# A change to a kernel

A Trainium2 kernel in raw Bass. Each change is traced through the code before it is run; then its result is given, and at the end why.

## The inputs

From the reference program:

~~~python
D_MODEL = 1024
BATCH = 1
SEQ = 512
DEPTH = 2
CHUNK = 64
N_EVEN = (DEPTH + 1) // 2
N_ODD = DEPTH // 2
GLA_HEADS = 4
GLA_DK = 64
GLA_DV = 128
GLA_GATE_RANK = 16
GLA_TAU = 16.0
SWA_Q_HEADS = 8
SWA_KV_HEADS = 2
SWA_HEAD_DIM = 64
SWA_WINDOW = 128
SWA_WINDOW_CHUNKS = SWA_WINDOW // CHUNK
ROPE_THETA = 10000.0
GDN_HEADS = 8
GDN_DK = 128
GDN_DV = 128
CONV_K = 4
CONV_CH = 2 * GDN_HEADS * GDN_DK + GDN_HEADS * GDN_DV
D_FF = ((8 * D_MODEL + 3 * 256 - 1) // (3 * 256)) * 256
ALPHA = (2 * DEPTH) ** 0.25
BETA_INIT = (8 * DEPTH) ** -0.25
LN_EPS = 1e-5
RMS_EPS = 1e-6
EVEN_WIDTHS = (GLA_HEADS * GLA_DK, GLA_HEADS * GLA_DK, GLA_HEADS * GLA_DV, GLA_GATE_RANK,
               GLA_HEADS * GLA_DV, SWA_Q_HEADS * SWA_HEAD_DIM, SWA_KV_HEADS * SWA_HEAD_DIM,
               SWA_KV_HEADS * SWA_HEAD_DIM)
EVEN_IN = sum(EVEN_WIDTHS)
EVEN_MIX = GLA_HEADS * GLA_DV + SWA_Q_HEADS * SWA_HEAD_DIM
ODD_WIDTHS = (CONV_CH, GDN_HEADS, GDN_HEADS, GDN_HEADS * GDN_DV)
def setup_inputs(seed: int = 0) -> dict:
    key = jax.random.key(seed)
    ks = jax.random.split(key, 24)
    f32 = jnp.float32
    nrm = lambda kk, shape, scale: jax.random.normal(kk, shape, f32) * scale
    dt0 = jnp.exp(jax.random.uniform(ks[10], (N_ODD, GDN_HEADS), f32, math.log(1e-3), math.log(1e-1)))
    return {
        'x': nrm(ks[0], (BATCH, SEQ, D_MODEL), 1.0),
        'ev_w_in': nrm(ks[1], (N_EVEN, D_MODEL, EVEN_IN), D_MODEL ** -0.5),
        'ev_gla_w_a2': nrm(ks[2], (N_EVEN, GLA_GATE_RANK, GLA_HEADS * GLA_DK), GLA_GATE_RANK ** -0.5),
        'ev_gla_b_a': nrm(ks[3], (N_EVEN, GLA_HEADS * GLA_DK), 0.1),
        'ev_gla_norm_g': 1.0 + nrm(ks[4], (N_EVEN, GLA_HEADS * GLA_DV), 0.02),
        'ev_swa_sinks': nrm(ks[5], (N_EVEN, SWA_Q_HEADS), 1.0),
        'ev_w_out': nrm(ks[6], (N_EVEN, EVEN_MIX, D_MODEL), BETA_INIT * EVEN_MIX ** -0.5),
        'od_w_in': nrm(ks[7], (N_ODD, D_MODEL, ODD_IN), D_MODEL ** -0.5),
        'od_conv_w': nrm(ks[8], (N_ODD, CONV_K, CONV_CH), CONV_K ** -0.5),
        'od_a_log': jnp.log(jax.random.uniform(ks[9], (N_ODD, GDN_HEADS), f32, 1.0, 16.0)),
        'od_dt_bias': dt0 + jnp.log(-jnp.expm1(-dt0)),
        'od_norm_g': 1.0 + nrm(ks[11], (N_ODD, GDN_DV), 0.02),
        'od_w_out': nrm(ks[12], (N_ODD, ODD_MIX, D_MODEL), BETA_INIT * ODD_MIX ** -0.5),
        'ffn_w_gate': nrm(ks[13], (DEPTH, D_MODEL, D_FF), D_MODEL ** -0.5),
        'ffn_w_up': nrm(ks[14], (DEPTH, D_MODEL, D_FF), D_MODEL ** -0.5),
        'ffn_w_down': nrm(ks[15], (DEPTH, D_FF, D_MODEL), BETA_INIT * D_FF ** -0.5),
        'ln1_g': 1.0 + nrm(ks[16], (DEPTH, D_MODEL), 0.02),
        'ln1_b': nrm(ks[17], (DEPTH, D_MODEL), 0.02),
        'ln2_g': 1.0 + nrm(ks[18], (DEPTH, D_MODEL), 0.02),
        'ln2_b': nrm(ks[19], (DEPTH, D_MODEL), 0.02),
    }
def setup_inputs(seed=0):
    import zlib
    import numpy as np
    out = dict(_drawn_inputs(seed))
    spreads = {}
    factors = {'ev_gla_w_a2': 3.332,
     'ev_gla_b_a': 8.0,
     'ev_gla_norm_g': 8.0,
     'ev_swa_sinks': 8.0,
     'od_norm_g': 67.017}
    for name, (base, spread) in spreads.items():
        noise = np.random.default_rng([zlib.crc32(name.encode()), seed]).standard_normal(out[name].shape)
        drawn = base * np.exp(spread * noise) if base else spread * noise
        out[name] = jnp.asarray(drawn.astype(out[name].dtype))
    for name, factor in factors.items():
        out[name] = (out[name] * factor).astype(out[name].dtype)
    return out
~~~

## The kernel

This version passes the check below. Parts that the changes do not touch are left out, as marked.

~~~python
from contextlib import ExitStack
import numpy as np
import concourse.bass as bass
from concourse import mybir
F32 = mybir.dt.float32
F32R = mybir.dt.float32r
I32 = mybir.dt.int32
ALU = mybir.AluOpType
ACT = mybir.ActivationFunctionType
AX = mybir.AxisListType.X
P = 128
D = 1024
SEQ = 512
NT = SEQ // P
KD = D // P
# ... lines 16 to 71 left out
def weight_plan(A):
    blocks = []
    def add(name, w, k0, nk, c0, width):
        view = w[k0 * P:(k0 + nk) * P, c0:c0 + width].rearrange("(k p) n -> p k n", p=P)
        blocks.append((name, k0, nk, width, view))
    def add_tm(name, w, kt, c0, width):
        k0 = 0
        while k0 < kt:
            nk = (kt - k0) % 4 or 4
            add(name, w, k0, nk, c0, width)
            k0 += nk
# ... lines 83 to 97 left out
    for half in range(2):
        add_tm(("mix", 0, half), A["ev_w_out"][0], KD, half * 512, 512)
# ... lines 100 to 105 left out
    for half in range(2):
        add_tm(("mix", 1, half), A["od_w_out"][0], KD, half * 512, 512)
# ... lines 108 to 114 left out
FILLERS = {(0, -1): ("og", 0, 0), (0, 0): ("og", 0, 1), (0, 1): ("og", 0, 2), (0, 2): ("og", 0, 3),
           (1, 1): ("og", 1, 0), (1, 3): ("og", 1, 1), (2, 1): ("og", 1, 2), (2, 3): ("og", 1, 3),
           (3, 1): ("mix", 1, 0, 0), (3, 3): ("mix", 1, 0, 1)}
TAIL_FILLERS = {0: [("mix", 0, 0, 0), ("mix", 0, 0, 1)], 1: [("mix", 1, 0, 2)]}
FILLED = set(FILLERS.values()) | set(TAIL_FILLERS[0]) | set(TAIL_FILLERS[1])
OG_ORDER = [FILLERS[k] for k in sorted(FILLERS) if FILLERS[k][0] == "og"]
def unit_plan():
# ... lines 122 to 141 left out
    u += [("mix", 0, half, t) for half in range(2) for t in tiles if ("mix", 0, half, t) not in FILLED]
    ln(1)
    ffn(0)
    ln(2)
    for i, n in enumerate(CONV_ORDER):
        u.append(("conv", n))
        if i == 1:
            u.append(("ba_fm",))
        if i == 2:
            u.append(("ba",))
        if i == DECAY_AT:
            u.append(("decay",))
        if i == ROWS32_AT:
            u += [("dr32", 0), ("dr32", 1)]
        if i == GRAM_FROM:
            u += [("gr32", 0), ("gr32", 1)]
        if i == QGRAM_FROM:
            u += [("qg32", 0), ("qg32", 1)]
    for t in tiles:
        def filler(place):
            return [FILLERS[t, place]] if (t, place) in FILLERS else []
        def both(*names):
            return [(name, t, hg) for name in names for hg in range(2)]
        gram = [("gram", t, 32), ("gram", t, 64)]
        m1, ds = [("m1", t, 32)], [("ds", t, 32)]
        if t == 0:
# ... lines 168 to 176 stand in the diff
    u += [("mix", 1, half, t) for half in range(2) for t in tiles if ("mix", 1, half, t) not in FILLED]
    ln(3)
    ffn(1)
    held = {(name, j): 6 + j for name in ("gr32", "qg32") for j in range(2)}
    uses, slots, turn, ring = [0] * 8, {}, 0, list(range(8))
    for key in u:
        if key == ("conv", CONV_ORDER[0]):
            ring, turn = list(range(6)), 0
        elif key == ("conv", CONV_ORDER[BLOCKS_AT]):
            ring, turn = list(range(4)), 0
        elif key == FILLERS[0, -1]:
            ring, turn = [0, 1, 2, 3, 6, 7, 4, 5], 0
        if key in held:
            b = held[key]
        else:
            b = ring[turn % len(ring)]
            turn += 1
        slots[key] = (b, uses[b])
        uses[b] += 1
    return slots
def trunk_kernel(nc, A, out):
    blocks = weight_plan(A)
    NB = len(blocks)
    slot = unit_plan()
    first_block = {}
    for b, blk in enumerate(blocks):
        first_block.setdefault(blk[0], b)
    ctx = ExitStack()
    with ctx:
# ... lines 206 to 328 left out
        banks = [ctx.enter_context(nc.psum_tensor(f"bank{i}", [P, 512], F32)) for i in range(8)]
# ... lines 330 to 346 left out
        def bank(key):
            return banks[slot[key][0]]
# ... lines 349 to 373 left out
        for b, (name, k0, nk, width, _) in enumerate(blocks):
# ... lines 375 to 408 left out
        def by_head(key, p0, n, width):
            return bank(key)[p0:p0 + n, 0:GDN_H * width].rearrange("p (h c) -> p h c", h=GDN_H)
        SPLIT_IN = {("og", 1): 0, ("mix", 1, 0): 2}
# ... lines 412 to 415 left out
        def _(sp):
            def load_block(b):
                name, k0, nk, width, view = blocks[b]
# ... lines 419 to 464 left out
            load_until(first_block[("mix", 1, 0)])
# ... lines 466 to 470 left out
            def load_blocks(t):
                if t:
                    sp.wait_ge(s["blocks_spread"], t)
                    full(sp, ("ds", t - 1, 32))
# ... lines 475 to 479 left out
            load_until(first_block[("mix", 1, 1)])
# ... lines 481 to 496 left out
        def _(pool):
# ... lines 498 to 521 left out
            def gate_times_norm(place, t):
                name = FILLERS.get((t, place))
                if name is not None and name[0] == "og":
                    taken(pool, name)
                    gs = gate_s[:, name[2], name[1] * 512:(name[1] + 1) * 512].rearrange("p (h n) -> p h n", h=4)
                    pool.tensor_tensor(gs, gs, onorm_row[:, :].unsqueeze(1).broadcast_to([P, 4, P]), ALU.mult)\
                        .then_inc(s["gate_ready"], 1)
# ... lines 529 to 535 left out
            def prepare(t):
                if t == 0:
                    full(pool, ("dr32", 1))
                for hg in range(2):
                    hs = hsl[hg]
                    pool.tensor_tensor(GU[:, hs, :], o_upto[:, :].unsqueeze(1).broadcast_to([P, 4, P]),
                                       gdec[:, t, hs].unsqueeze(2).broadcast_to([P, 4, P]), ALU.mult)\
                        .then_inc(s["gu_ready"], 1)
            def spread_blocks(t):
                pool.wait_ge(s["blocks_landed"], 64 * (t + 1))
                if t:
                    full(pool, ("u", t - 1, 1))
                own = o_own[:, :].unsqueeze(1).unsqueeze(3).broadcast_to([P, GDN_H, P // SB, SB])
                pool.tensor_tensor(SS[:, :, :].rearrange("p h (q c) -> p h q c", c=SB),
                                   blocks_in[:, :, 1, :].unsqueeze(2).broadcast_to([P, GDN_H, P // SB, SB]), own,
                                   ALU.mult).then_inc(s["blocks_spread"], 1)
            def delta_rule():
                pool.wait_ge(consts, 16 * (N_CONST + N_CONST_ODD))
                pool.wait_ge(s["x_affine"], 4 * NT)
                prepare(0)
                for t in range(NT):
                    for hg in range(2):
                        taken(pool, ("drow", t, hg))
                        pool.tensor_tensor(GT[:, hsl[hg], :], GU[:, hsl[hg], :],
                                           o_negt[:, :].unsqueeze(1).broadcast_to([P, 4, P]), ALU.add)\
                            .then_inc(s["gt_arg"], 1)
                    for place in range(-1, 1):
# ... lines 563 to 582 stand in the diff
                            split_lo(first_block[name] + 1)
                gate_output(NT - 1)
            for b in range(2, NB):
                if first_block[("og", 1)] <= b < first_block[("mix", 1, 1)]:
                    continue
                split_lo(b)
                if b == first_block[("gr",)] + 1:
                    for t in range(NT):
                        taken(pool, ("gr", t))
                        pool.tensor_tensor(g_r[:, t, :], g_r[:, t, :], g_norm[:, :], ALU.mult)\
                            .then_inc(s["gr_ready"], 1)
                if b in turned:
                    low_parts(turned[b])
                    if turned[b] == 2:
                        pool.wait_ge(s["ba_hi_ready"], 1)
                        pool.tensor_tensor(ba_lo[:, :, :], ba_raw[:, :, :], ba_hi[:, :, :].bitcast(F32), ALU.subtract)\
                            .then_inc(s["ba_lo_ready"], 1)
                if b in affine:
                    i, t = affine[b]
                    n = 2 * (NT * (i - 1) + t)
                    full(pool, ("xT", i, KD - 1))
                    pool.wait_ge(s["ln_landed"], 32 * i)
                    pool.tensor_tensor(x_tm[:, t, :], x_tm[:, t, :], ln_rows[:, 0, :], ALU.mult)\
                        .then_inc(s["x_affine"], 1)
                    pool.wait_ge(s["x_affine"], n + 1)
                    pool.tensor_tensor(x_tm[:, t, :], x_tm[:, t, :], ln_rows[:, 1, :], ALU.add)\
                        .then_inc(s["x_affine"], 1)
# ... lines 610 to 612 left out
        def _(act):
# ... lines 614 to 619 left out
            def split_to(b):
                while split[0] <= min(b, NB - 1):
                    i = split[0]
                    act.wait_ge(w_landed[i % 2], 16 * (i // 2 + i % 2))
                    if i >= 2:
                        act.wait_ge(*block_end[i - 2])
                        low_weights_all(act, i - 2)
                    for c in pieces(i):
                        act.activation(w_hi[:, i % 2, c], w_raw[:, i % 2, c], ACT.Copy).then_inc(w_hi_ready, 1)
                    split[0] += 1
# ... lines 630 to 643 left out
            def ffn(layer):
                for f in range(0, KF, 2):
                    b = first_block[("gate", layer, f)]
                    split_to(b + 1)
                    for j in range(2):
# ... lines 649 to 651 left out
                        take(act.activation(f_ab[:, j, :], bank(("gate", layer, f + j))[:, :], ACT.Silu),
                             ("gate", layer, f + j))
                    split_to(b + 2)
# ... lines 655 to 657 left out
                    split_to(b + 3)
            def fm4(key):
                return bank(key)[:, :].rearrange("p (k n) -> p k n", k=4)
# ... lines 661 to 674 left out
            split_to(1)
            for k in range(5, KD):
                round_first(k)
            split_to(first_block[("gq",)])
            act.wait_ge(zeroed, 8)
            for t in range(NT):
                full(act, ("skv", t))
                act.activation(s_v[:, t, :], bank(("skv", t))[:, KVH * HD:2 * KVH * HD], ACT.Copy)\
# ... lines 683 to 686 left out
            split_to(first_block[("gk",)])
            for n in range(2):
                full(act, ("gq", n))
                take(act.activation(g_q[:, n, :], bank(("gq", n))[:, :], ACT.Copy, scale=GDK ** -0.5), ("gq", n))
            split_to(first_block[("ga",)])
            for n in range(2):
                full(act, ("gk", n))
                take(act.activation(g_k[:, n, :], bank(("gk", n))[:, :], ACT.Copy), ("gk", n))
            split_to(first_block[("gv",)])
            full(act, ("ga",))
            take(act.activation(g_ga[:, :], bank(("ga",))[0:GRANK, :], ACT.Copy), ("ga",))
            split_to(first_block[("gv",)] + 1)
# ... lines 699 to 712 left out
            split_to(first_block[("gr",)])
            for t in range(NT):
                full(act, ("gv", t))
                take(act.activation(g_v[:, t, :], bank(("gv", t))[:, :], ACT.Copy), ("gv", t))
            split_to(first_block[("gr",)] + 1)
            for t in range(NT):
                full(act, ("kd", t))
                take(act.activation(g_kdt[:, :, :], bank(("kd", t))[:, 0:2 * P].rearrange("p (k n) -> p k n", k=2),
# ... lines 721 to 726 left out
                take(act.activation(g_r[:, t, :], bank(("gr", t))[:, :], ACT.Silu), ("gr", t))
                if t == NT - 1:
                    split_to(first_block[("mix", 0, 0)])
                for g in range(KVH):
                    full(act, ("probT", t, g))
                    take(act.activation(s_pT[:, g, :], bank(("probT", t, g))[:, :], ACT.Copy), ("probT", t, g))
                if t == NT - 1:
                    split_to(first_block[("mix", 0, 0)] + 1)
# ... lines 735 to 740 left out
            split_to(first_block[("mix", 0, 1)])
            full(act, ("mix", 0, 0, NT - 1))
            split_to(first_block[("gate", 0, 0)])
            layer_norm(1)
            split_to(first_block[("gate", 0, 0)] + 1)
            round_x(1)
            ffn(0)
            split_to(first_block[("conv", KD)])
            layer_norm(2)
            split_to(first_block[("conv", KD)] + 1)
# ... lines 751 to 761 left out
            for i, n in enumerate(CONV_ORDER):
                split_to(first_block[("conv", n - n % 2)] + 1)
                full(act, ("conv", n))
                act.activation(conv_acc(i), bank(("conv", n))[:, :], ACT.Copy,
# ... lines 766 to 805 left out
            split_to(first_block[("og", 0)] + 1)
            silu_conv(len(CONV_ORDER) - 1)
            act.wait_ge(s["rk2_ready"], 1)
            act.activation(vscale[:, :, :], rk2[:, :, :], ACT.Sqrt)
            act.wait_ge(s["ssq_ready"], 1)
            act.activation(rq[:, :, :], ssq[:, 1, :, :], ACT.Sqrt, bias=eps[:, 1:2]).then_inc(s["rn_ready"], 1)
            def filler(t, place):
                name = FILLERS.get((t, place))
                if name is not None and name[0] == "og":
                    full(act, name)
                    take(act.activation(gate_s[:, name[2], name[1] * 512:(name[1] + 1) * 512], bank(name)[:, :],
                                        ACT.Silu), name)
            def output_rstd(t):
                act.wait_ge(s["ov_ready"], 2 * (t + 1))
                act.activation(oms[:, :], oms[:, :], ACT.Sqrt, scale=1.0 / P, bias=eps[:, 1:2])\
                   .then_inc(s["or_ready"], 1)
            for t in range(NT):
                filler(t, -1)
                for hg in range(2):
                    full(act, ("kTM", t, hg))
                    take(act.activation(KH[:, hsl[hg], :], fm4(("kTM", t, hg)), ACT.Copy), ("kTM", t, hg))
                for hg in range(2):
                    full(act, ("drow", t, hg))
                    act.activation(EE[:, hsl[hg], :], fm4(("drow", t, hg)), ACT.Exp).then_inc(s["e_ready"], 1)
                for hg in range(2):
                    act.wait_ge(s["gt_arg"], 2 * t + hg + 1)
                    act.activation(GT[:, hsl[hg], :], GT[:, hsl[hg], :], ACT.Exp).then_inc(s["gt_exp"], 1)
                filler(t, 0)
# ... lines 834 to 856 stand in the diff
            output_rstd(NT - 1)
            round_o(1, NT - 1)
            split_to(first_block[("mix", 1, 1)])
            full(act, ("mix", 1, 0, NT - 1))
            split_to(first_block[("gate", 1, 0)])
            layer_norm(3)
            split_to(first_block[("gate", 1, 0)] + 1)
            round_x(3)
            ffn(1)
            split_to(NB - 1)
            layer_norm(4)
        @block_.vector
        def _(dve):
            steps = [0]
            def link(ins):
                steps[0] += 1
                ins.then_inc(s["dve_step"], 1)
                dve.wait_ge(s["dve_step"], steps[0])
            def k4(key):
                return bank(key)[:, :].rearrange("p (k n) -> p k n", k=4)
            def across(col, n):
                return col.unsqueeze(2).broadcast_to([col.shape[0], col.shape[1], n])
            def over_heads(mat, heads):
                return mat.unsqueeze(1).broadcast_to([mat.shape[0], heads, mat.shape[1]])
            def round_x(i):
                gcol = 32 * ((i + 1) % 2) + 8 * ((i - 1) // 2)
                def low(k):
# ... lines 884 to 886 left out
                for k in range(KD):
# ... lines 888 to 890 left out
                    src = bank(("xT", i, k))[:, :]
# ... lines 892 to 933 left out
            def add_sublayer(i, group, layer, half, t):
# ... lines 935 to 941 left out
                take(dve.scalar_tensor_tensor(cols, cols, ALPHA, bank(key)[:, :], ALU.mult, ALU.add), key)
                taken(dve, key)
                dve.bn_stats(stats[:, t, half, :], cols).then_inc(s["half_stats"], 1)
            def ffn(layer):
                for f in range(KF):
# ... lines 947 to 949 left out
                    take(dve.tensor_tensor(f_ab[:, 2 + f % 2, :], bank(("up", layer, f))[:, :], f_ab[:, f % 2, :],
# ... lines 951 to 977 left out
            for t in range(NT):
                full(dve, ("sq", t))
                dst = q_rot[:, t, :].rearrange("p (h d) -> p h d", h=QH)
                take(rotate(bank(("sq", t))[:, :].rearrange("p (h d) -> p h d", h=QH), dst, t, QH), ("sq", t))
            taken(dve, ("sq", NT - 1))
            for t in range(NT):
                dve.wait_ge(s["sv_copied"], t + 1)
                even = k_pad[:, t, :, :].rearrange("p (g e) c -> p g e c", e=2)
                src = bank(("skv", t))[:, 0:KVH * HD].rearrange("p (h d) -> p h d", h=KVH)
# ... lines 987 to 990 left out
            for i, (dst, n) in enumerate(((lnc, 66), (convw, 96))):
                full(dve, ("const", i))
                take(dve.tensor_copy(dst[:, 0:n], bank(("const", i))[:, 0:n]), ("const", i))
            for n in range(2):
                full(dve, ("a2", n))
                take(dve.tensor_scalar(g_B[:, n, :], bank(("a2", n))[:, :], lnc[:, 64 + n:65 + n], None, ALU.add),
# ... lines 997 to 1025 left out
            for t in range(NT):
# ... lines 1027 to 1042 left out
                for c in range(2):
# ... lines 1044 to 1046 left out
                    for h in range(GH):
                        rows = slice((h % 2) * GDK, (h % 2 + 1) * GDK)
                        col = (2 * t + c + 1) * CH - 1
                        ins = dve.scalar_tensor_tensor(
                            g_S[rows, (v + 1) % 2, h // 2, :], g_S[rows, v % 2, h // 2, :],
                            g_e[rows, h // 2, col:col + 1], bank(key)[rows, h * GDV:(h + 1) * GDV],
# ... lines 1053 to 1079 left out
                take(dve.tensor_tensor(o_tm[:, t % 2, 512:D].rearrange("p (h n) -> p h n", h=QH),
                                       bank(key)[:, :].rearrange("p (h n) -> p h n", h=QH),
# ... lines 1082 to 1087 left out
            layer_norm(1, "mix", 0)
# ... lines 1089 to 1097 left out
            def bank16(key):
                return bank(key)[:, :].rearrange("p (m c) -> p m c", c=SB)
# ... lines 1100 to 1123 left out
            for i, n in enumerate(CONV_ORDER):
# ... lines 1125 to 1127 left out
                for back in range(1, CONV_K):
                    tap = (CONV_K - 1 - back) * 3 * KD + n
                    dst = conv_acc(i)[:, back:]
                    ins = dve.scalar_tensor_tensor(dst, bank(key)[:, 0:SEQ - back], convw[:, tap:tap + 1], dst,
# ... lines 1132 to 1135 left out
                if i == 1:
                    full(dve, ("ba_fm",))
                    take(dve.tensor_copy(ba_fm[:, :], bank(("ba_fm",))[0:BA, :]), ("ba_fm",))
                if i == 2:
                    full(dve, ("ba",))
                    take(dve.tensor_copy(ba[:, :, :], bank(("ba",))[:, 0:NT * 2 * GDN_H].rearrange("p (t c) -> p t c", t=NT)),
# ... lines 1142 to 1153 left out
                if i == DECAY_AT:
                    full(dve, ("decay",))
                    take(dve.tensor_copy(dec[:, :, :, :].rearrange("p a t h -> p (a t h)"),
                                         bank(("decay",))[:, 0:4 * TH]), ("decay",))
# ... lines 1158 to 1211 left out
            def out_square_sum(t):
                for hg in range(2):
                    dve.wait_ge(s["o_sq"], 2 * t + hg + 1)
                    dve.tensor_reduce(oms[:, hsl[hg]], M1[:, hsl[hg], :], AX, ALU.add).then_inc(s["ov_ready"], 1)
            def filler(t, place):
                name = FILLERS.get((t, place))
                if name is not None and name[0] == "mix":
                    add_sublayer(3, *name)
            dve.wait_ge(s["x_affine"], 4 * NT)
            for t in range(NT):
                H = range(2)
                def scaled_gram():
                    for lv, dst, rows in ((32, G_small, slice(0, P)), (64, G_large, slice(HALF, P))):
                        key = ("gram", t, lv)
                        full(dve, key)
                        take(dve.tensor_tensor(dst, by_head(key, rows.start, P - rows.start, lv),
                                               across(dec[rows, 2 if lv == 64 else 3, t, :], lv), ALU.mult), key)
                def small_product():
                    key = ("m1", t, 32)
                    full(dve, key)
                    take(dve.tensor_tensor(M_small, by_head(key, 0, 96, 32), across(dec[0:96, 3, t, :], 32), ALU.mult), key)
                def small_blocks():
                    key = ("ds", t, 32)
                    full(dve, key)
                    dve.wait_ge(s["blocks_spread"], t + 1)
                    dve.tensor_copy(SS[0:32, :, 32:64], by_head(key, 0, 32, 32))
# ... lines 1238 to 1245 stand in the diff
                                           k4(("vTM", t, hg)), across(vscale[:, t, hsl[hg]], P), ALU.mult),
                         ("vTM", t, hg))
                for hg in H:
                    hs = hsl[hg]
                    dve.wait_ge(s["e_ready"], 2 * t + hg + 1)
                    full(dve, ("drow", t, hg))
                    take(dve.tensor_tensor(GU[:, hs, :], k4(("drow", t, hg)), across(dec[:, 0, t, hs], P),
                                           ALU.subtract), ("drow", t, hg))
                dve.tensor_copy(edl[:, :], EE[:, :, P - 1]).then_inc(s["edl_ready"], 1)
                if t:
                    small_blocks()
                else:
                    scaled_gram()
                if t:
                    for hg in H:
                        out_scale(t - 1, hg)
                for hg in H:
                    full(dve, ("qk", t, hg))
                    dve.wait_ge(s["gt_exp"], 2 * t + hg + 1)
                    take(dve.tensor_tensor(GT[:, hsl[hg], :], k4(("qk", t, hg)), GT[:, hsl[hg], :], ALU.mult),
                         ("qk", t, hg))
                filler(t, 1)
                if t == 0:
                    small_product()
                    small_blocks()
                def state_part(hg):
                    key = ("kS", t, hg)
                    full(dve, key)
                    for h in range(4 * hg, 4 * hg + 4):
                        vt = qkv[:, 2 * KD + h, tile_cols[t]]
                        ins = dve.scalar_tensor_tensor(vt, k4(key)[:, h % 4, :], nbexp[:, t, h:h + 1], vt,
                                                       ALU.mult, ALU.add)
                    take(ins, key)
                if t:
                    state_part(0)
                key = ("m1", t, 64)
                full(dve, key)
                take(dve.tensor_tensor(M_large, by_head(key, 0, HALF, HALF), across(dec[0:HALF, 2, t, :], HALF), ALU.mult),
                     key)
# ... lines 1285 to 1296 stand in the diff
                    take(dve.tensor_tensor(OO[:, hsl[hg], :], k4(key), across(rq[:, t, hsl[hg]], P),
                                           ALU.mult), key)
                for hg in H if t < NT - 1 else ():
                    key = ("kv", t, hg)
                    full(dve, key)
                    if t == 0:
                        take(dve.tensor_copy(ST[:, hsl[hg], :], k4(key)), key)
                        continue
                    for h in range(4 * hg, 4 * hg + 4):
                        ins = dve.scalar_tensor_tensor(ST[:, h, :], ST[:, h, :], edl[:, h:h + 1],
                                                       k4(key)[:, h % 4, :], ALU.mult, ALU.add)
                    take(ins, key)
            out_square_sum(NT - 1)
            for hg in range(2):
                out_scale(NT - 1, hg)
            for key in TAIL_FILLERS[1]:
                add_sublayer(3, *key)
            round_o(1, NT - 1)
            layer_norm(3, "mix", 1)
            round_x(3)
            ffn(1)
            layer_norm(4, "down", 1)
        @block_.tensor
        def _(pe):
            def fill(key):
                b, nth = slot[key]
                if nth:
                    pe.wait_ge(bank_taken[b], nth)
                return bank(key)
            def done(ins, key):
                ins.then_inc(bank_full[slot[key][0]], 1)
# ... lines 1328 to 1344 left out
            def fm_block(b, keys, fresh=None, width=P):
# ... lines 1346 to 1348 left out
                for n, k in steps:
# ... lines 1350 to 1353 left out
                    ps = fill(keys[n]) if k == 0 else bank(keys[n])
                    ins = mm3(ps[:, :], weights(b, k, n * P, P), xcols(k, ALL), k == 0, k == KD - 1)
                    if k == KD - 1:
                        done(ins, keys[n])
            def tm_group(name, wait_k, src=xcols, kt=KD, in_turn=False, tiles=range(NT), pair_last=False):
                b = first_block[name]
                while b < NB and blocks[b][0] == name:
                    _, k0, nk, width, _v = blocks[b]
                    if pair_last and k0 + nk + blocks[b + 1][2] == kt:
                        break
                    steps = [(kk, t) for kk in range(nk) for t in tiles]
                    if in_turn and k0 + nk == kt:
                        steps = [(kk, t) for t in tiles for kk in range(nk)]
                    waited = -1
                    for kk, t in steps:
                        if kk > waited:
                            weights_there(b, kk)
                            wait_k(k0 + kk)
                            waited = kk
                        key = (*name, t)
                        ps = fill(key) if k0 + kk == 0 else bank(key)
                        ins = mm3(ps[:, 0:width], src(k0 + kk, tile_cols[t]), weights(b, kk, 0, width),
                                  k0 + kk == 0, k0 + kk == kt - 1)
                        if k0 + kk == kt - 1:
                            done(ins, key)
                    if k0 + nk < kt:
                        ins.then_inc(w_used, 1)
                    b += 1
                if not pair_last:
                    return
                for t in tiles:
                    for bb in (b, b + 1):
                        _, k0, nk, width, _v = blocks[bb]
                        for kk in range(nk):
                            if t == tiles[0]:
                                weights_there(bb, kk)
                                wait_k(k0 + kk)
                            ins = mm3(bank((*name, t))[:, 0:width], src(k0 + kk, tile_cols[t]),
                                      weights(bb, kk, 0, width), k0 + kk == 0, k0 + kk == kt - 1)
# ... lines 1393 to 1412 stand in the diff
                    for k in range(KD):
                        ps = fill(("xT", i, k)) if t == 0 else bank(("xT", i, k))
                        ins = pe.transpose(ps[:, tile_cols[t]], x_tm[:, t, k * P:(k + 1) * P], eye[:, :])
                        if t == NT - 1:
                            done(ins, ("xT", i, k))
            def turn_o(layer, t):
                for i in range(2):
                    if layer == 0:
                        pe.wait_ge(s["o_even"], t + 1)
                        taken(pe, ("sout", t))
                    else:
                        pe.wait_ge(s["o_odd"], 2 * t + i + 1)
                    ps = fill(("oT", layer, t, i))
                    for j in range(4):
                        k = 4 * i + j
                        src = o_tm[:, t % 2, k * P:(k + 1) * P] if layer == 0 else OO[:, k, :]
                        ins = pe.transpose(ps[:, j * P:(j + 1) * P], src, eye[:, :])
                    done(ins, ("oT", layer, t, i))
            def mix_and_norm(layer):
                def have(k):
                    taken(pe, ("oT", layer, NT - 1, k // 4))
                for half in range(2):
                    tiles = [t for t in range(NT) if ("mix", layer, half, t) not in FILLED]
                    tm_group(("mix", layer, half), have, in_turn=half == 1, tiles=tiles)
                turn_x(2 * layer + 1)
            def ffn(layer):
# ... lines 1439 to 1449 left out
            for _ in range(16):
                pe.matmul(bank(("skv", NT - 1))[:, :], warm[:, 0:P], warm[:, :], start=True, stop=True)
# ... lines 1452 to 1455 left out
            for i, (src, n) in enumerate(((vec_rows, 66), (conv_rows, 96))):
                ps = fill(("const", i))
                done(pe.transpose(ps[:, 0:n], src[0:n, :], eye[0:n, 0:n]), ("const", i))
# ... lines 1459 to 1461 left out
            for t in range(NT):
                ps = fill(("qT", t))
# ... lines 1464 to 1466 left out
                done(ins, ("qT", t))
                ps = fill(("kT", t))
# ... lines 1469 to 1471 left out
                done(ins, ("kT", t))
            taken(pe, ("ga",))
            for n in range(2):
                ps = fill(("a2", n))
                done(pe.matmul(ps[:, :], g_a2[:, n * P:(n + 1) * P], g_ga[:, :], start=True, stop=True), ("a2", n))
# ... lines 1477 to 1490 left out
            def chunk_state(t, c):
                rows = slice(c * CH, (c + 1) * CH)
                ps = fill(("gstate", t, c))
# ... lines 1494 to 1496 left out
                done(ins, ("gstate", t, c))
            for t in range(NT):
                for g in range(KVH):
                    ps = fill(("score", t, g))
# ... lines 1501 to 1508 left out
                    done(ins, ("score", t, g))
                ps = fill(("kd", t))
                for n in range(2):
                    ins = pe.transpose(ps[:, n * P:(n + 1) * P], g_kd[:, n, tile_cols[t]], eye[:, :])
                done(ins, ("kd", t))
                tile_of(("gr", t))
                ps = fill(("gattn", t))
# ... lines 1516 to 1518 left out
                done(ins, ("gattn", t))
                taken(pe, ("kd", t))
                chunk_state(t, 0)
                go = fill(("gout", t))
# ... lines 1523 to 1532 left out
                done(ins, ("gout", t))
                for g in range(KVH):
                    pe.wait_ge(s["s_prob"], KVH * t + g + 1)
                    ps = fill(("probT", t, g))
                    for j in range(4):
                        ins = pe.transpose(ps[:, j * P:(j + 1) * P], s_p[:, g, j * P:(j + 1) * P], eye[:, :])
                    done(ins, ("probT", t, g))
                ps = fill(("sout", t))
# ... lines 1541 to 1549 left out
                done(ins, ("sout", t))
                if t:
                    turn_o(0, t - 1)
            for key in TAIL_FILLERS[0]:
                tile_of(key)
# ... lines 1555 to 1558 left out
            def own_products(name, n0, i0, h):
                pe.wait_ge(s["conv_silu"], i0 + h + 1)
                for t in range(NT):
                    ps = fill((name, t // 2)) if h == 0 and t % 2 == 0 else bank((name, t // 2))
# ... lines 1563 to 1566 left out
                    if t % 2 and h == KD - 1:
                        done(ins, (name, t // 2))
            fm_block(first_block[("conv", KD)], [("conv", KD), ("conv", KD + 1)], fresh=2)
            for i, n in enumerate(CONV_ORDER):
                b = first_block[("conv", n - n % 2)]
                if i >= 2:
                    ps = fill(("conv", n))
# ... lines 1574 to 1577 left out
                    done(ins, ("conv", n))
                if i == 1:
                    ps = fill(("ba_fm",))
# ... lines 1581 to 1583 left out
                    done(ins, ("ba_fm",))
                if i == 2:
                    taken(pe, ("ba_fm",))
                    ps = fill(("ba",))
                    for t in range(NT):
                        ins = pe.transpose(ps[:, t * BA:(t + 1) * BA], ba_fm[:, tile_cols[t]], eye[0:BA, 0:BA])
                    done(ins, ("ba",))
                if i == DECAY_AT:
                    ps = fill(("decay",))
# ... lines 1593 to 1598 left out
                    done(pe.matmul(ps[:, TH:2 * TH], ones[:, :].broadcast_to([P, P]), g, start=True, stop=True), ("decay",))
                if i == ROWS32_AT:
                    pe.wait_ge(s["dec32"], 1)
                    for j in range(2):
                        done(pe.matmul(fill(("dr32", j))[:, :], o_ones32[:, :],
# ... lines 1604 to 1609 left out
            def per_head(key, fn):
                ps = fill(key)
                for q in range(4):
                    ins = fn(ps[:, q * P:(q + 1) * P], 4 * key[-1] + q)
                done(ins, key)
            def mul(o, a, b_):
                return pe.matmul(o, a, b_, start=True, stop=True)
            for t in range(NT):
                tc_ = tile_cols[t]
                H = range(2)
                filler(t, -1)
# ... lines 1621 to 1624 left out
                def grams():
                    for lv in LEVELS:
                        ps = fill(("gram", t, lv))
# ... lines 1628 to 1631 left out
                        done(ins, ("gram", t, lv))
                def small_product():
                    taken(pe, ("gram", t, 32))
                    pe.wait_ge(s["blocks_landed"], 64 * (t + 1))
                    ps = fill(("m1", t, 32))
                    for h in range(GDN_H):
                        for q in (0, 2):
                            rows = slice((q + 1) * SB, (q + 2) * SB)
                            ins = mul(ps[q * SB:(q + 1) * SB, h * SB:(h + 1) * SB], G_small[rows, h, :],
                                      blocks_in[rows, h, 1, :])
                    done(ins, ("m1", t, 32))
                def small_blocks():
                    taken(pe, ("m1", t, 32))
                    ps = fill(("ds", t, 32))
                    for h in range(GDN_H):
                        for q in (0, 2):
                            rows = slice(q * SB, (q + 1) * SB)
                            ins = mul(ps[rows, h * SB:(h + 1) * SB], blocks_in[rows, h, 0, :], M_small[rows, h, :])
                    done(ins, ("ds", t, 32))
                if t:
                    grams()
                for hg in H:
                    per_head(("kTM", t, hg), lambda o, h: pe.transpose(o, qkv[:, KD + h, tc_], eye[:, :]))
                for hg in H:
                    per_head(("vTM", t, hg), lambda o, h: pe.transpose(o, qkv[:, 2 * KD + h, tc_], eye[:, :]))
                if t == 0:
                    pe.wait_ge(s["t_blk_ready"], 1)
                else:
                    small_product()
                for hg in H:
                    pe.wait_ge(s["gu_ready"], 2 * t + hg + 1)
                    ps = fill(("drow", t, hg))
                    done(mul(ps[:, :], ones[:, :].broadcast_to([P, P]),
                             GU[:, hsl[hg], :].rearrange("p a b -> p (a b)")), ("drow", t, hg))
                filler(t, 0)
                if t:
                    small_blocks()
                else:
                    grams()
                for hg in H:
                    per_head(("qk", t, hg), lambda o, h: mul(o, qkv[:, KD + h, tc_], qkv[:, h, tc_]))
# ... lines 1673 to 1680 stand in the diff
                taken(pe, ("ds", t, 32))
                taken(pe, ("gram", t, 64))
                ps = fill(("m1", t, 64))
                for h in range(GDN_H):
                    ins = mul(ps[0:HALF, h * HALF:(h + 1) * HALF], G_large[:, h, :], SS[HALF:P, h, HALF:P])
                done(ins, ("m1", t, 64))
                ps = fill(("tt", t))
# ... lines 1688 to 1696 stand in the diff
                for h in range(GDN_H):
                    ins = mul(ps[0:HALF, h * HALF:(h + 1) * HALF], T_upper[:, h, :], M_large[:, h, :])
                done(ins, ("ds", t, 64))
                if t:
                    pe.wait_ge(s["q_decayed"], 2 * t)
                    for hg in H:
                        ps = fill(("o", t, hg))
# ... lines 1704 to 1715 stand in the diff
                    ps = bank(("o", t, hg)) if t else fill(("o", t, hg))
                    for q in range(4):
                        h = 4 * hg + q
                        ins = pe.matmul(ps[:, q * P:(q + 1) * P], GT[:, h, :], EE[:, h, :],
                                        start=t == 0 and q == 0, stop=q == 3, skip_group_check=True)
                    done(ins, ("o", t, hg))
                for hg in H if t < NT - 1 else ():
                    pe.wait_ge(s["kd_ready"], 2 * t + hg + 1)
                    per_head(("kv", t, hg), lambda o, h: mul(o, KH[:, h, :], EE[:, h, :]))
            for key in TAIL_FILLERS[1]:
                tile_of(key)
            turn_o(1, NT - 1)
            mix_and_norm(1)
            ffn(1)
_INS = ["x", "ev_w_in", "ev_gla_w_a2", "ev_gla_b_a", "ev_gla_norm_g", "ev_swa_sinks", "ev_w_out", "od_w_in",
        "od_conv_w", "od_a_log", "od_dt_bias", "od_norm_g", "od_w_out", "ffn_w_gate", "ffn_w_up", "ffn_w_down",
        "ln1_g", "ln1_b", "ln2_g", "ln2_b"]
def kernel(**inputs):
    import concourse.bacc as bacc
    from concourse.bass_utils import run_bass_kernel_spmd
    nc = bacc.Bacc("TRN2", target_bir_lowering=False, num_devices=1)
    arrays, views = {}, {}
    given = {n: np.ascontiguousarray(inputs[n]) for n in _INS}
    given.update(shape_constants())
    given["x_fm"] = np.ascontiguousarray(given["x"][0].T)
    for name, a in given.items():
# ... lines 1742 to 1747 left out
~~~

## The check

Each version is built for the chip and then run in the instruction-level simulator with its race detector on. The run must end, and the outputs must be finite and agree with the reference within bounds. A version can fail by a data race, a semaphore race, a deadlock, NaN or inf, wrong values, a read of memory that it has not written, or a refusal by the build. The simulator fills memory that was never written with NaN and refuses most reads of bytes that still belong to an earlier tile. The race detector takes semaphore waits and drains, with what follows from them, as order. Queue order serves between TensorE's matmuls and transposes, except in the row-tile case below; on another engine it does not order a compute instruction's write after an earlier compute instruction's read, whatever the distance. It also counts as data races, when nothing orders them, two engines on one PSUM bank and 32-partition quadrant, reads included; two matmuls from different row tiles of one tiling mode into one bank and quadrant; and two Pool instructions in which different Q7 cores both read or both write the same 16 partitions, the cores being counted from each operand's start partition. A wait on an engine's compute instruction covers its earlier compute instructions. Most reads of SBUF or PSUM bytes last written under another tensor's name are refused, padding included.

## Change 1, to the kernel above

~~~diff
--- before.py
+++ after.py
@@ -168,9 +168,9 @@
             u += filler(-1) + both("kTM", "vTM", "drow") + filler(0) + gram + both("qk") + filler(1) + m1 + filler(2) + ds
         else:
             u += gram + both("kTM", "vTM") + m1 + both("drow") + ds + both("qk") + filler(1) + both("kS")
-        u += [("m1", t, 64), ("tt", t)]
+        u += [("m1", t, 64), ("tt", t)] + filler(3)
         u += [("oT", 1, t - 1, 0), ("oT", 1, t - 1, 1)] if t else []
-        u += filler(3) + [("ds", t, 64)]
+        u += [("ds", t, 64)]
         u += both("o", "u") if t else both("u", "o")
         u += both("kv") if t < NT - 1 else []
     u += TAIL_FILLERS[1] + [("oT", 1, NT - 1, 0), ("oT", 1, NT - 1, 1)]
@@ -563,20 +563,20 @@
                         gate_times_norm(place, t)
                     if t == 0:
                         spread_blocks(0)
-                    for place in range(1, 3):
-                        gate_times_norm(place, t)
                     for hg in range(2) if t else ():
                         full(pool, ("qk", t, hg))
                         pool.wait_ge(s["e_ready"], 2 * t + hg + 1)
                         q = qkv[:, 4 * hg:4 * hg + 4, tile_cols[t]]
                         pool.tensor_tensor(q, q, EE[:, hsl[hg], :], ALU.mult).then_inc(s["q_decayed"], 1)
+                    gate_times_norm(1, t)
                     if t:
                         gate_output(t - 1)
                     if t + 1 < NT:
                         prepare(t + 1)
-                    gate_times_norm(3, t)
                     if t + 1 < NT:
                         spread_blocks(t + 1)
+                    gate_times_norm(2, t)
+                    gate_times_norm(3, t)
                     for name in (("og", 1), ("mix", 1, 0)):
                         if t == SPLIT_IN[name]:
                             split_lo(first_block[name])
@@ -834,23 +834,23 @@
                 if t:
                     output_rstd(t - 1)
                 filler(t, 1)
-                filler(t, 2)
                 full(act, ("tt", t))
                 take(act.activation(T_upper, by_head(("tt", t), 0, HALF, HALF), ACT.Copy), ("tt", t))
                 if t:
                     round_o(1, t - 1)
-                filler(t, 3)
                 full(act, ("ds", t, 64))
                 take(act.activation(SS[0:HALF, :, HALF:P], by_head(("ds", t, 64), 0, HALF, HALF), ACT.Copy), ("ds", t, 64))
-                for name in SPLIT_IN:
-                    if t == SPLIT_IN[name]:
-                        split_to(first_block[name] + 1)
                 act.wait_ge(s["edl_ready"], t + 1)
                 if t:
                     act.wait_ge(s["q_decayed"], 2 * t)
                 for hg in range(2):
                     full(act, ("u", t, hg))
                     take(act.activation(EE[:, hsl[hg], :], fm4(("u", t, hg)), ACT.Copy), ("u", t, hg))
+                filler(t, 2)
+                filler(t, 3)
+                for name in SPLIT_IN:
+                    if t == SPLIT_IN[name]:
+                        split_to(first_block[name] + 1)
                 for hg in range(2):
                     taken(act, ("o", t, hg))
                     act.activation(M1[:, hsl[hg], :], OO[:, hsl[hg], :], ACT.Square).then_inc(s["o_sq"], 1)
@@ -1238,8 +1238,8 @@
                     take(dve.tensor_copy(SS[64:96, :, 96:128], by_head(key, 64, 32, 32)), key)
                 if t:
                     scaled_gram()
+                    small_product()
                     out_square_sum(t - 1)
-                    small_product()
                 for hg in H:
                     full(dve, ("vTM", t, hg))
                     take(dve.tensor_tensor(qkv[:, 2 * KD + 4 * hg:2 * KD + 4 * hg + 4, tile_cols[t]],
@@ -1285,12 +1285,12 @@
                 if t:
                     state_part(1)
                     round_o(1, t - 1)
-                filler(t, 3)
                 taken(dve, ("kTM", t, 1))
                 for hg in H if t < NT - 1 else ():
                     hs = hsl[hg]
                     dve.tensor_tensor(KH[:, hs, :], KH[:, hs, :], across(to_end[:, t, hs], P), ALU.mult)\
                        .then_inc(s["kd_ready"], 1)
+                filler(t, 3)
                 for hg in H:
                     key = ("o", t, hg)
                     full(dve, key)
@@ -1393,20 +1393,21 @@
                     done(ins, (*name, t))
             def no_wait(k):
                 pass
-            def tile_of(key):
+            def tile_of(key, k0=0, k1=KD):
                 b = first_block[key[:-1]]
-                if key[0] == "mix":
+                if key[0] == "mix" and k0 == 0:
                     for i in range(2):
                         taken(pe, ("oT", key[1], key[-1], i))
-                ps = fill(key)
-                for k in range(KD):
+                ps = fill(key) if k0 == 0 else bank(key)
+                for k in range(k0, k1):
                     weights_there(b + k // 4, k % 4)
                     ins = mm3(ps[:, :], xcols(k, tile_cols[key[-1]]), weights(b + k // 4, k % 4, 0, 512),
                               k == 0, k == KD - 1)
-                done(ins, key)
-            def filler(t, place):
+                if k1 == KD:
+                    done(ins, key)
+            def filler(t, place, k0=0, k1=KD):
                 if (t, place) in FILLERS:
-                    tile_of(FILLERS[t, place])
+                    tile_of(FILLERS[t, place], k0, k1)
             def turn_x(i):
                 for t in range(NT):
                     pe.wait_ge(s["z_norm"], NT * (i - 1) + t + 1)
@@ -1673,8 +1674,9 @@
                 filler(t, 1)
                 if t == 0:
                     small_product()
-                    filler(t, 2)
+                    filler(t, 2, 0, 2)
                     small_blocks()
+                    filler(t, 2, 2, 4)
                 for hg in H if t else ():
                     taken(pe, ("kv", t - 1, hg))
                     per_head(("kS", t, hg), lambda o, h: mul(o, qkv[:, KD + h, tc_], ST[:, h, :]))
@@ -1688,9 +1690,10 @@
                 for h in range(GDN_H):
                     ins = pe.transpose(ps[0:HALF, h * HALF:(h + 1) * HALF], SS[0:HALF, h, 0:HALF], eye[0:HALF, 0:HALF])
                 done(ins, ("tt", t))
+                filler(t, 2, 4, 6)
+                filler(t, 3, 0, 6)
                 if t:
                     turn_o(1, t - 1)
-                filler(t, 3)
                 taken(pe, ("m1", t, 64))
                 taken(pe, ("tt", t))
                 ps = fill(("ds", t, 64))
@@ -1704,12 +1707,15 @@
                         for q in range(4):
                             pe.matmul(ps[:, q * P:(q + 1) * P], qkv[:, 4 * hg + q, tc_], ST[:, 4 * hg + q, :],
                                       start=q == 0, stop=False, skip_group_check=True)
+                filler(t, 2, 6, 7)
                 taken(pe, ("ds", t, 64))
                 for hg in H:
                     taken(pe, ("vTM", t, hg))
                     if t:
                         taken(pe, ("kS", t, hg))
                     per_head(("u", t, hg), lambda o, h: mul(o, SS[:, h, :], qkv[:, 2 * KD + h, tc_]))
+                filler(t, 2, 7, 8)
+                filler(t, 3, 6, 8)
                 for hg in H:
                     taken(pe, ("u", t, hg))
                     taken(pe, ("qk", t, hg))
~~~

### Trace

1. The diff, hunk by hunk.
- `unit_plan`: `filler(3)` moves from after the two `oT` units to before them, changing banks for `(1,3)`, `(2,3)`, `(3,3)` and the `oT` units.
- Pool: the `q_decayed` products precede `gate_times_norm(1, t)`; places 2 and 3 go after `prepare` and `spread_blocks`. Touches `gate_s`, `qkv`, `GU`, `SS`.
- Act: fillers 2 and 3 and the weight split go after the `u` copies. Touches `T_upper`, `SS`, `EE`, `gate_s`, `w_hi`.
- DVE: `small_product()` precedes `out_square_sum(t - 1)`. Touches `M_small`, `M1`, `oms`.
- DVE: `filler(t, 3)` goes after the `KH` scaling.
- PE: `tile_of` and `filler` gain a k range; only `k0 == 0` fills and only `k1 == KD` signals.
- PE, three call hunks: filler (0,2) runs as 0-2, 2-4, 4-6, 6-7, 7-8; filler (t,3) as 0-6, 6-8.

2. Banks at t=0. The ring is [0,1,2,3,6,7,4,5] from filler (0,-1), turn 0. Then: kTM 1,2; vTM 3,6; drow 7,4; og01 5; gram 0,1; qk 2,3; og02 6; m1-32 7; og03 4; ds-32 5; m1-64 0; tt 1; ds-64 2; u 3,6; o 7,4; kv 5,0. Does anything enter bank 4 while og03 is open? The next use is o(0,1), turn 22. PE finishes og03 with `filler(t, 2, 7, 8)` after `u` and before `o`. The start flags of ds-32, m1-64, tt, ds-64 and u act in banks 5, 0, 1, 2, 3 and 6; the Trainium skill's PSUM page limits a first-matmul clear to its own 2 KiB bank, so og03's partial sum survives.

3. Banks at t=1, turns 25 to 51: gram 1,2; kTM 3,6; vTM 7,4; m1-32 5; drow 0,1; ds-32 2; qk 3,6; og10 7; kS 4,5; m1-64 0; tt 1; og11 2 (turn 42); oT 3,6; ds-64 7; o 4,5; u 0,1; kv 2,3. og11 is done after u (turn 49), and its bank's next unit is kv0 at turn 50, filled after. For t=2 the pair is turns 69 and 77. For t=3 the filler is turn 96 and the next use is the tail `("mix", 1, 0, 2)` at 104, which PE fills after the loop. PE's fill order, tt, filler 3, `turn_o`, ds-64, matches the new plan, so each bank's use count agrees.

4. K coverage. (0,2) covers 0-2-4-6-7-8; the two partial calls under `if t == 0` lack nothing, since (t,2) exists only for t=0. (t,3) covers 0-6-8. `k == 0` starts and `k == KD - 1` stops exactly once. `weights_there(b + k // 4, k % 4)` still precedes every product.

5. Can the x columns change during the long tile? If `round_o(1, t - 1)` fills the columns `xcols` reads for mix, it writes tile t-1. At t=1 that is tile 0 while og11 reads tile 1; at t=2 tile 1 while og13 reads tile 3; at t=3 tile 2 while mix(1,0,1) reads tile 1. og10 and og12 finish on PE before any turn of their tile. Mix (3,3) waits for both `oT` units of tile 1 at `k0 == 0`, before its first read. No overlap.

6. Pool, `q` product. Is PE still reading q? `full(pool, ("qk", t, hg))` comes first. EE is awaited by `e_ready`. Act overwrites EE only after `act.wait_ge(s["q_decayed"], 2 * t)`. The dropped gate wait was not needed here.

7. Pool, `prepare(t + 1)`. It rewrites GU, which Pool itself read in `GT = GU + o_negt`; queue order is no order for that. At t=0, `taken(pool, og01)` at place 0 still comes first, and Act took og01 (`filler(t, 0)`) after waiting `gt_arg` 1 and 2. At t=1 and 2, `gate_times_norm(1, t)` still precedes `prepare`, and Act's `filler(t, 1)` comes after both `gt_arg` waits. This gate stayed above `prepare`, so this link stands.

8. Pool, `spread_blocks(t + 1)`. It overwrites SS after `full(pool, ("u", t, 1))`. PE's u waits `taken(("ds", t, 64))`, Act's SS copy, and ds-64 follows the DVE blocks and the tt transposes. Dropping the place-3 gate before it takes away nothing.

9. `gate_ready` order. Pool issues (0,-1), (0,0), (0,1), (0,2), (1,1), (1,3), (2,1), (2,3), which is the order of `OG_ORDER`. `gate_output(0)` at t=1 follows og10; `gate_output(1)` at t=2 follows og01 and og11; `gate_output(2)` at t=3 follows og02 and og12. The body of `gate_output` is left out, but no gate of its own tile comes later than it.

10. Act. After the move, u copies wait for `edl_ready` t+1 and `q_decayed`, neither depending on fillers 2 or 3. PE issues u, then the filler's last products, then waits `taken(("u", t, hg))`. Act takes u, then waits the filler's full. No cycle. The split of og1 at t=0 still follows the take of og03, and that of mix at t=2 the take of og13; both blocks' reads precede those `done`s. The definition of `block_end` is left out.

11. Does Pool's gate wait close a loop? At t=0 Pool waits `taken` og03, then `split_lo`. PE's way to og03's end needs ds-64, u's operands and Act, none waiting on Pool's later work. PE's next `drow` needs `gu_ready`, already issued by `prepare(1)`. `spread_blocks(1)` needs SP's load, which waits `blocks_spread` 1 and full ds(0,32). All precede.

12. DVE swap. Could `M_small` share bytes with `M1`, so that the product destroys squares not yet summed? The declarations are left out. In the code before the change DVE read all of M1 and then wrote `M_small`, with only `full` of m1-32 between; PE's m1-32 waits gram-32's take, which precedes the reduce, and its bank's take, also earlier. The detector does not accept queue order there; whether `full` orders that DVE write after its read is in lines left out. The two are likely disjoint. Does `M_small` itself need the moved `o_sq` wait? Its last reader is PE's ds-32 of t-1, and `full` of the new m1-32 covers that. `oms` is still written after the `o_sq` waits.

13. DVE filler 3. Only (3,3) is a mix, and at t=3 the `KH` loop is empty, so the visible order barely changes. At t=3 DVE waits for mix(1,0,1), finished after u. u needs `kS` taken (`state_part(1)`, earlier), vTM taken, and ds-64 taken by Act, whose m1-64 DVE took earlier. `round_o(1, 2)` on DVE waits for `turn_o`, which PE reaches after k 0-6; that partial waits only for ds-32's bank, tile 1's oT and split weights. No cycle.

14. Fill waits at the new banks for t=1: oT 3,6 wait qk's takes; ds-64 in 7 waits og10's take on Act's `filler(1, 1)`, earlier than tt; kv0 in 2 waits og11's take, after the u copies; kv1 in 3 waits oT's take by `round_o`. Act and DVE reach all of these without needing kv. At t=2 gram-32 in 6 waits oT(1,0,1), likewise taken earlier.

15. Weighing. No printed line gives an unordered pair or a cycle. The riskiest new access is og03's partial sum left open across six other units, closed by bank 4 having no other use until turn 22; the next is `prepare` rewriting GU, closed by `gate_times_norm(1, t)` staying above it. What remains is in lines left out, `block_end` and `gate_output`. The forecast is a pass.

Verdict before the run: it passes the check (chance of passing: 87 in 100).

### Result

The version passed the check. It also gave the right result on a Trainium2 chip.

## Why change 1 passed

A near version deadlocked:

~~~text
DeadlockException: Deadlock detected!
simulate(): machine quiescent with 13 timeline(s) still parked — deadlock:
  Core 0: PL waits for an instruction of its own.
  Core 0: PL is stuck at I-800 (TensorTensor, kernel.py:535): gate_ready (Sem212) is 4 and must be >= 5. PL I-802 (TensorTensor, kernel.py:527) would add 1, but comes 1 instruction after this wait, on the same engine; 3 more instructions would add to it.
  Core 0: ACT is stuck at I-1979 (Activation, kernel.py:642): bank_full6 (Sem106) is 26 and must be >= 27. PE I-8833 (Matmult, kernel.py:1430) would add 1, but comes 4 instructions after I-8829, where PE is stuck; 15 more instructions would add to it.
[cut]
~~~

From that version to this one:

~~~diff
--- before.py
+++ after.py
@@ -569,7 +569,7 @@
                         q = qkv[:, 4 * hg:4 * hg + 4, tile_cols[t]]
                         pool.tensor_tensor(q, q, EE[:, hsl[hg], :], ALU.mult).then_inc(s["q_decayed"], 1)
+                    gate_times_norm(1, t)
                     if t:
                         gate_output(t - 1)
-                    gate_times_norm(1, t)
                     if t + 1 < NT:
                         prepare(t + 1)
~~~

The easiest place to break is Pool's own order at t=1. At t=0 Pool issues four gate products, for places (0,-1), (0,0), (0,1) and (0,2), so `gate_ready` reaches 4. The fifth is (1,1), `("og", 1, 0)`, the second half of tile 0's gate. `gate_output(0)`, called at t=1, needs that half. In this version `gate_times_norm(1, t)` stands above `gate_output(t - 1)`, so the fifth increment is issued first.

The near version had the two calls the other way round. Its message shows the result: Pool is stuck at I-800 with `gate_ready` 4 where 5 is needed, and I-802, which would add 1, comes one instruction later on the same engine. The rule that decides comes from the message: an engine cannot meet its wait by an instruction queued behind it. Act, at I-1979, and PE, at I-8829, are parked too, likely behind the tile 0 output that Pool withheld.

The moves to places 2 and 3 do no such harm: `("og", 1, 1)` is issued at t=1 and first needed by `gate_output(1)` at t=2. The split tiles hold because each keeps a bank that no other unit enters before its last product.

The trace in hindsight. The forecast was right. Step 9 decided it: it listed the gate increments in order and set `gate_output(0)` after og10, the order the near version broke. The bank turns 22, 42, 50, 69, 77, 96 and 104 recount as stated. Step 9 rested on the left-out body of `gate_output`; the message now confirms that it waits on `gate_ready` for 5. Step 12 rested on buffers whose declarations are left out and took their separation as likely; step 5 rested on the left-out `round_o`, step 10 on `block_end`. The pass settles these for the simulator. The closing step named the open PSUM tile and `GU` as riskiest rather than the gate order.

To carry over. When products that raise a semaphore are moved past other work on one engine, count the increments issued before each wait on that same engine, at the first trip that needs the new total.
